# A change to a kernel

A Trainium2 kernel in raw Bass. Each change is traced through the code before it is run; then its result is given, and at the end why.

## The inputs

From the reference program:

~~~python
D_MODEL = 1024
BATCH = 1
SEQ = 256
DEPTH = 2
CTX_LEN = 256
GRID_W = 64
N_HEADS = 8
QK_NOPE = 64
QK_ROPE = 32
QK_DIM = QK_NOPE + QK_ROPE
V_DIM = 64
Q_LORA = 384
KV_LORA = 256
ROPE_BASE = 10000.0
Q_BLOCK = 128
ATTN_W = N_HEADS * V_DIM
ATTN_SCALE = QK_DIM ** -0.5
POOL_WINDOWS = (2, 4, 8, 16)
POOL_GROUPS = 4
POOL_GC = 128
POOL_W = POOL_GROUPS * POOL_GC
FFT_GROUPS = 4
FFT_GC = 128
FFT_W = FFT_GROUPS * FFT_GC
N_BRANCH = 3
OFF_Q = 0
OFF_KV = OFF_Q + Q_LORA
OFF_KR = OFF_KV + KV_LORA
OFF_POOL = OFF_KR + QK_ROPE
OFF_FFT = OFF_POOL + POOL_W
OFF_GATE = OFF_FFT + FFT_W
IN_COLS = OFF_GATE + N_BRANCH * D_MODEL
D_FF = 2816
N_EXPERTS = 8
TOP_K = 2
D_FF_EXPERT = 2816
N_DENSE = (DEPTH + 1) // 2
N_MOE = DEPTH // 2
EPS = 1e-6
kernel_name = "hybrid_mla_pool_fourier_moe_dit"
_drawn_inputs = setup_inputs
def setup_inputs(seed: int = 0) -> dict:
    key = jax.random.key(seed)
    ks = iter(jax.random.split(key, 40))
    D = D_MODEL
    def nrm(shape, scale):
        return jax.random.normal(next(ks), shape, jnp.float32) * scale
    def gain(shape):
        return 1.0 + nrm(shape, 0.02)
    return {
        'x': nrm((BATCH, SEQ, D), 1.0),
        'c': nrm((BATCH, D), 1.0),
        'ctx': nrm((BATCH, CTX_LEN, D), 1.0),
        'c_ctx': nrm((D,), 1.0),
        'w_mod': nrm((DEPTH, D, 6 * D), 0.5 * D ** -0.5),
        'b_mod': nrm((DEPTH, 6 * D), 0.02),
        'g_norm1': gain((DEPTH, D)),
        'w_in': nrm((DEPTH, D, IN_COLS), D ** -0.5),
        'b_gate': nrm((DEPTH, N_BRANCH * D), 0.02),
        'g_q': gain((DEPTH, Q_LORA)),
        'w_uq': nrm((DEPTH, Q_LORA, N_HEADS, QK_DIM), Q_LORA ** -0.5),
        'g_kv': gain((DEPTH, KV_LORA)),
        'w_ukv': nrm((DEPTH, KV_LORA, N_HEADS, QK_NOPE + V_DIM), KV_LORA ** -0.5),
        'w_pool': nrm((DEPTH, POOL_GROUPS, POOL_GC, POOL_GC), POOL_GC ** -0.5),
        's_pool': 1.0 + nrm((DEPTH, POOL_W), 0.1),
        'w_oa': nrm((DEPTH, ATTN_W, D), ATTN_W ** -0.5),
        'w_ob': nrm((DEPTH, POOL_W, D), POOL_W ** -0.5),
        'w_oc': nrm((DEPTH, FFT_W, D), FFT_W ** -0.5),
        'w_out': nrm((DEPTH, D, D), D ** -0.5),
        'g_norm2': gain((DEPTH, D)),
        'ffn_w1': nrm((N_DENSE, D, D_FF), D ** -0.5),
        'ffn_w3': nrm((N_DENSE, D, D_FF), D ** -0.5),
        'ffn_w2': nrm((N_DENSE, D_FF, D), D_FF ** -0.5),
        'moe_router': nrm((N_MOE, D, N_EXPERTS), D ** -0.5),
        'moe_bias': nrm((N_MOE, N_EXPERTS), 0.01),
        'moe_w1': nrm((N_MOE, N_EXPERTS, D, D_FF_EXPERT), D ** -0.5),
        'moe_w3': nrm((N_MOE, N_EXPERTS, D, D_FF_EXPERT), D ** -0.5),
        'moe_w2': nrm((N_MOE, N_EXPERTS, D_FF_EXPERT, D), D_FF_EXPERT ** -0.5),
        'g_final': gain((D,)),
    }
def setup_inputs(seed=0):
    import zlib
    import numpy as np
    out = dict(_drawn_inputs(seed))
    spreads = {}
    factors = {'ctx': 3.38,
     'g_norm1': 5.706,
     'b_gate': 8.0,
     'g_q': 8.0,
     'g_kv': 8.0,
     'g_norm2': 3.626,
     'moe_bias': 3.604,
     'g_final': 2.732}
    for name, (base, spread) in spreads.items():
        noise = np.random.default_rng([zlib.crc32(name.encode()), seed]).standard_normal(out[name].shape)
        drawn = base * np.exp(spread * noise) if base else spread * noise
        out[name] = __import__('jax').numpy.asarray(drawn.astype(out[name].dtype))
    for name, factor in factors.items():
        out[name] = (out[name] * factor).astype(out[name].dtype)
    return out
~~~

## The kernel

This version passes the check below. Parts that the changes do not touch are left out, as marked.

~~~python
import concourse.bass as bass
from concourse import mybir
from concourse.alu_op_type import AluOpType as ALU
ACT = mybir.ActivationFunctionType
F32 = mybir.dt.float32
F32R = mybir.dt.float32r
I32 = mybir.dt.int32
U32 = mybir.dt.uint32
AX = mybir.AxisListType.X
P = 128
D = 1024
KD = D // P
SEQ = 256
T = 2 * SEQ
DEPTH = 2
HEADS = 8
NOPE = 64
ROPE = 32
# ... lines 19 to 22 left out
KQ = Q_LORA // P
KKV = KV_LORA // P
# ... lines 25 to 35 left out
MODS = 6 * KD
# ... lines 37 to 45 left out
DENSE_SPLIT = 2
# ... lines 47 to 54 left out
BESIDE = 2 * KD
# ... lines 56 to 61 left out
LINE = 512
# ... lines 63 to 72 left out
CHUNKS = len(HWS)
# ... lines 74 to 76 left out
DOWNS = [[(0, b) for b in range(8)], [(1, b) for b in range(6)], [(1, 6)] + [(2, b) for b in range(7)]]
# ... lines 78 to 93 left out
    at = UNITS * x - len(DOWNS[-1]) // 2 if x else 0
# ... lines 95 to 104 left out
    for at, kind, c in expert_steps(x):
# ... lines 106 to 114 left out
    for layer in range(DEPTH):
# ... lines 116 to 133 left out
class Walk:
    def __init__(self):
        self.first, self.place, at, ends = {}, {}, 0, set()
# ... lines 137 to 160 left out
    def units_up_to(self, *key):
        return self.first[key + ("end",)] // SPLIT_BLOCKS + 1
EARLY_MODS = 2 * KD
GC = 512
GT = GC // P
GROUP_UNITS = KD // 2
EARLY_GROUPS = EARLY_MODS // GT
# ... lines 168 to 188 left out
    for layer in range(DEPTH):
# ... lines 190 to 224 left out
    for layer in range(DEPTH):
# ... lines 226 to 247 left out
def build(nc, A):
    walk = Walk()
# ... lines 250 to 258 left out
        def take(self, name, shape, dtype=F32):
            size = 4
            for n in shape[1:]:
                size *= n
            if size >= LINE:
                self.line()
            t = nc.alloc_sbuf_tensor_at(name, shape, dtype, offset=self.at)
            self.at = -(-(self.at + size) // 32) * 32
            assert self.at <= end, (name, self.at - end)
            return t
    fixed = Region(base)
    xT = fixed.take("xT", [P, KD, T])
    y_rows = Region(base).take("y_rows", [P, KD, T], F32R)
    ones = fixed.take("ones", [P, P])
    ident = fixed.take("ident", [P, P])
    iota = fixed.take("iota", [P, P])
    before = fixed.take("before", [P, P])
# ... lines 276 to 279 left out
    mod = fixed.take("mod", [P, DEPTH, 2, MODS])
    b_mod = fixed.take("b_mod", [P, DEPTH, MODS])
    gains = fixed.take("gains", [P, 2 * DEPTH + 1, KD])
    coef = fixed.take("coef", [P, 2 * DEPTH, 2, KD])
# ... lines 284 to 321 left out
    dense.at = tables_at + 18 * LINE
# ... lines 323 to 330 left out
    h_hi = dense.take("h_hi", [P, KD, T], F32R)
    h_lo_at = dense.at
    h_lo = dense.take("h_lo", [P, KD, T], F32R)
# ... lines 334 to 350 left out
    ym_hi = Region(free + KB * T * 4).take("ym_hi", [P, KD, T], F32R)
    nr = Region(free)
# ... lines 353 to 361 stand in the diff
        return {"n1_0": sq_ends, "fin": sq_fin}.get(tag, sq_between)
    def square_slot(tag, k):
        if tag == "fin":
            return k
        return 0 if k == 0 else 1 + (k - 1) % 2
    mw_b = Region(nr.at).take("mw_b", [P, EARLY_UNITS // 2, 2, GC])
    m_rows = Region(end // LINE * LINE - EARLY_GROUPS * GC * 4).take("m_rows", [P, EARLY_GROUPS * GC])
# ... lines 369 to 371 left out
    pick = on_crow.take("pick", [P, 2])
# ... lines 373 to 412 left out
    nr.line()
    o_fin = nc.alloc_sbuf_tensor_at("o_fin", [P, KD, SEQ], F32, offset=nr.at)
    junk = {
        "in": Region(br_at + 2 * KB * T * 4).take("junk_in", [P, D]),
        "gate": Region(rt_at).take("junk_gate", [P, D]),
        "upu": Region(dw_at).take("junk_ffn", [P, D]),
# ... lines 419 to 427 stand in the diff
            sems[name] = nc.alloc_semaphore(name)
        return sems[name]
# ... lines 430 to 455 left out
    def halves(layer, n):
        per = 2 * BESIDE // len(items(layer))
        return [divmod(i, 2) for i in range(per * n, per * (n + 1))]
    norms = [("n1_0", 0), ("n2_0", 0), ("n1_1", 0), ("n2_1", SEQ), ("fin", SEQ)]
# ... lines 460 to 470 left out
        return ps[5 + k % 3]
    def last_used(p):
        return passed("e_used", p) + STAGE + MOE_UNITS
    def bank(tag):
        return ps[0 if tag == "fin" else 6]
# ... lines 476 to 487 stand in the diff
        return (KD - 2) * nth(tag) + k
    SPLIT_BESIDE = {"n2_0": ("out", 0, KD - 1), "n1_1": ("down", 1, KD - 1)}
    EARLY_CONSTS = 6
    TABLES = 9
    FLUSH_TILES = [EARLY_MODS] + [EARLY_MODS + flush_units(i) for i in range(3)]
    assert FLUSH_TILES[0] >= 2 * KD and FLUSH_TILES[1] >= 3 * KD and FLUSH_TILES[2] >= 5 * KD and FLUSH_TILES[3] == MODS
    assert EARLY_MODS + flush_units(3) == DEPTH * MODS
# ... lines 495 to 497 left out
    def _(sp):
# ... lines 499 to 519 left out
        for k in range(0, KD, 2):
            sp.dma_start(xT[:, k:k + 2, :], A["x"][:, k:k + 2, :]).then_inc(S(f"x_in{k // 4}"), 16)
# ... lines 522 to 536 left out
        for at, (kind, n) in enumerate(load_order(walk, direct_at)):
# ... lines 538 to 551 left out
        def experts(p):
            unit_of = [0]
            for w in range(MOE_UNITS):
                x, n, cols = unit_at(w)
# ... lines 556 to 560 left out
                sp.dma_start(estage[:, LANDING[w % STAGE], 0:cols], rows.rearrange("a p n -> p (a n)")).then_inc(S(f"e_in{w % STAGE}"), 16)
# ... lines 562 to 572 left out
    def _(act):
        split_at = [0]
        def split_hi(upto):
            while split_at[0] < min(upto, walk.units):
                u = split_at[0]
                act.wait_ge(S(f"split_in{u % DENSE_STAGE}"), 16 * (u // DENSE_STAGE + 1))
                if u >= DENSE_SPLIT:
                    act.wait_ge(S("walked"), walk.unit(u - DENSE_SPLIT))
                act.activation(whi[:, u % DENSE_SPLIT, :, :], stage[:, u % DENSE_STAGE, :].rearrange("p (b c) -> p b c", c=P), ACT.Copy)\
                    .then_inc(S("hi_done"), 1)
                split_at[0] += 1
        def square(tag, first, k):
            if tag == "n1_0":
                if k % 4 == 0:
# ... lines 587 to 599 stand in the diff
            act.activation(std[:, 0:n // P], var[:, 0:n // P], ACT.Sqrt).then_inc(S("norm_std"), 1)
        def norm(tag, first):
            n = T - first
            if tag != "n1_0":
                root(tag, first)
            if tag == "fin":
                for n, k in enumerate((0, 1, 4, 5)):
                    act.wait_ge(S("fin_nt"), n // 2 + 1)
                    act.activation(o_fin[:, k, :], nt[:, n // 2, n % 2 * SEQ:n % 2 * SEQ + SEQ], ACT.Copy,
                                   scale=gains[:, 2 * DEPTH, k:k + 1]).then_inc(S("out_a"), 1)
# ... lines 610 to 645 stand in the diff
        act.wait_ge(S("cond_in"), 16)
        act.activation(cond_t[:, :, :], cond_in[:, :, :], ACT.Tanh, scale=0.5).then_inc(S("cond_t"), 1)
        def row_tanh(times):
            act.wait_ge(S(f"cond_rows{times}"), 16)
            act.activation(crow[:, :, :], gw[:, :, :], ACT.Tanh, scale=0.5).then_inc(S("crow_t"), 1)
        for layer in range(DEPTH):
            lc = c0(layer)
            if layer == 0:
                for k in range(KD):
                    square("n1_0", 0, k)
# ... lines 656 to 662 left out
            for j, name in enumerate(TILES):
# ... lines 664 to 667 left out
                act.wait_ge(S("walked"), walk.tile("in", layer, j))
# ... lines 669 to 697 left out
            def pooled(g):
                act.wait_ge(S("pool_full"), earlier("pool_full", layer) + g + 1)
                act.activation(br[:, 1, g, lc:T], pool_bank(g)[:, 0:T - lc], ACT.Copy,
                               scale=s_pool[:, layer, g:g + 1]).then_inc(S("br_b"), 1)
# ... lines 702 to 726 left out
            per = len(todo) // HEADS
            def exps(n):
                _, _, keys = todo[n]
# ... lines 730 to 732 left out
                act.activation(prob[:, n % 2, 0:keys], ps[2 + n % 2][:, 0:keys], ACT.Exp, scale=SCALE,
                               bias=stat[:, 1, n % 4:n % 4 + 1], accum_out=stat[:, 2, n % 4:n % 4 + 1])\
                    .then_inc(S("prob"), 1)
            def probs_t(n):
                _, _, keys = todo[n]
# ... lines 738 to 741 left out
            def gate_tanh(m):
# ... lines 743 to 749 left out
                act.activation(gate[:, 0:T - lc], ps[0][:, 0:T - lc], ACT.Tanh, scale=0.5,
                               bias=half_b[:, layer, b * KD + j:b * KD + j + 1]).then_inc(S("gate"), 1)
# ... lines 752 to 769 left out
            def merged_hi(j):
                act.wait_ge(S("y_add"), earlier("y_add", layer) + KD + j + 1)
                act.activation(ym_hi[:, j, lc:T], yacc[:, j, lc:T], ACT.Copy, scale=0.5).then_inc(S("y_hi"), 1)
# ... lines 773 to 784 left out
            else:
                root("n2_1", lc)
            if layer == 0:
                def hidden_hi(i):
                    act.wait_ge(S("fu"), i + 1)
                    if i >= USLOTS:
                        act.wait_ge(S("walked"), walk.tile("down", 0, KD - 1))
                    act.activation(u_hi[:, i % USLOTS, :], fu[:, i % 2, :], ACT.Copy).then_inc(S("u_hi"), 1)
                for half, ks in enumerate(DOWN):
                    for i in ks:
# ... lines 795 to 801 stand in the diff
                        split_hi(walk.units_up_to("upu", i) + 2)
                        hidden_hi(i)
                    for j in range(KD):
                        split_hi(walk.units_up_to("down", half, j) + 1)
                        if half == 1:
                            square("n1_1", 0, j)
        for n in range(4):
            act.wait_ge(S("ht_full"), n + 1)
            act.wait_ge(S("norm_rstd"), nth("n2_1") + 1)
            act.activation(htok_hi[:, n % 2, n // 2 * 512:n // 2 * 512 + 512], ps[n][:, :], ACT.Copy, scale=rstd[:, n % 2:n % 2 + 1])\
                .then_inc(S("htok_hi"), 1)
        def experts(p):
            used = S("e_used")
            def gathered(b):
                for k in range(KD):
                    act.wait_ge(S("gt_full"), passed("gt_full", p) + KD * b + k + 1)
                    act.activation(xg[:, :, k, :], gather_bank(k)[:, 0:BATCH * SLOTS].rearrange("p (e s) -> p e s", s=SLOTS), ACT.Identity,
                                   bias=mod[:, 1, 1, 3 * KD + k:3 * KD + k + 1], scale=coef[:, 3, 1, k:k + 1]).then_inc(S("xg"), 1)
            def turned_selects(b):
                for q in range(2):
                    act.wait_ge(S("st_full"), passed("st_full", p) + 3 * b + q + 1)
                    x = BATCH * b + 2 * q
                    act.activation(selT[0:SLOTS, x:x + 2, :], ps[5 + q][0:SLOTS, :].rearrange("p (e t) -> p e t", t=SEQ), ACT.Copy).then_inc(S("selT"), 1)
                act.wait_ge(S("st_full"), passed("st_full", p) + 3 * b + 3)
                act.activation(w_slot[0:SLOTS, BATCH * b:BATCH * b + BATCH], ps[7][0:SLOTS, 0:BATCH], ACT.Copy).then_inc(S("w_slot"), 1)
            def rows_hi(e, x, v0, upto):
# ... lines 828 to 834 left out
                act.activation(y_rows[0:n, 0:2, 0:SEQ], ps[3][0:n, :].rearrange("p (a c) -> p a c", a=2), ACT.Copy, scale=slot).then_inc(S("y_hi_e"), 1)
                act.wait_ge(S("y_d"), passed("y_d", p) + parts_before(x))
                act.activation(y_rows[0:n, 2:4, 0:SEQ], y_d[0:n, :].rearrange("p (a c) -> p a c", a=2), ACT.Copy, scale=slot).then_inc(S("y_hi_e"), 1)
# ... lines 838 to 870 left out
        def last_rows_hi(p, tag, n):
# ... lines 872 to 877 left out
            act.activation(y_rows[0:rows, 2:4, 0:SEQ], y_d[0:rows, :].rearrange("p (a c) -> p a c", a=2), ACT.Copy, scale=slot).then_inc(S(f"{tag}_hi"), 1)
# ... lines 879 to 889 left out
    def _(dve):
        split_at = [0]
        def split_lo(upto):
            while split_at[0] < min(upto, walk.units):
                u = split_at[0]
                dve.wait_ge(S("hi_done"), u + 1)
                dve.tensor_tensor(wlo[:, u % DENSE_SPLIT, :, :], stage[:, u % DENSE_STAGE, :].rearrange("p (b c) -> p b c", c=P),
                                  whi[:, u % DENSE_SPLIT, :, :], ALU.subtract).then_inc(S("lo_done"), 1)
                split_at[0] += 1
        def inverse_root(tag, first):
            n = T - first
            dve.wait_ge(S("norm_ss"), summed(tag))
# ... lines 902 to 916 stand in the diff
            dve.tensor_tensor(sq[:, 0, 0:n], sq[:, 0, 0:n], sq[:, square_slot(tag, k), 0:n], ALU.add).then_inc(S("norm_add"), 1)
        def norm(tag, first):
# ... lines 919 to 926 stand in the diff
                    for k in (4 * g + 2, 4 * g + 3):
# ... lines 928 to 965 stand in the diff
                if (layer, i, s) == (1, 1, 0):
                    dve.sem_inc(S("norm_coef"), 1)
                    continue
                dve.scalar_tensor_tensor(coef[:, 2 * layer + i, s, :], mod[:, layer, s, at:at + KD], 1.0,
                                         gains[:, 2 * layer + i, :], ALU.add, ALU.mult)\
                    .then_inc(S("norm_coef"), 1)
        def early_mods(half):
            dve.wait_ge(S("mod_turned"), 2 * half + 2)
            cols = slice(GT * half, GT * half + GT)
            rows = ps[7][:, 0:2 * EARLY_MODS].rearrange("p (i j s) -> p i j s", s=2, i=2)
            bias = b_mod[:, 0, 0:EARLY_MODS].rearrange("p (i j) -> p i j", i=2)
            for s in (0, 1):
                to = mod[:, 0, s, 0:EARLY_MODS].rearrange("p (i j) -> p i j", i=2)
                dve.tensor_tensor(to[:, :, cols], rows[:, :, cols, s], bias[:, :, cols], ALU.add).then_inc(S("mods"), 1)
            dve.wait_ge(S("mods"), 2 * half + 2)
            for s in (0, 1):
                dve.scalar_tensor_tensor(coef[:, 0, s, cols], mod[:, 0, s, KD + GT * half:KD + GT * half + GT], 1.0, gains[:, 0, cols],
                                         ALU.add, ALU.mult).then_inc(S("norm_coef" if half else "first_coef"), 1)
        def mods(layer, first, last):
            dve.wait_ge(S("mod_unit"), unit[0])
            for s in (0, 1):
                upto = min(last, 2 * KD) if layer == 1 and s == 0 else last
# ... lines 988 to 1025 left out
        for layer in range(DEPTH):
# ... lines 1027 to 1093 left out
            per = len(todo) // HEADS
# ... lines 1095 to 1106 left out
            def row_max(n):
                _, _, keys = todo[n]
# ... lines 1109 to 1113 left out
            def normalise(n):
                _, _, keys = todo[n]
# ... lines 1116 to 1128 left out
            def merge(m):
# ... lines 1130 to 1136 left out
                else:
                    added = earlier("y_add", layer) + (j if b == 2 else KD + j)
# ... lines 1139 to 1174 left out
            if layer == 1:
                r_in = [(r_coef, coef[:, 3, 1, :]), (r_mod, mod[:, 1, 1, 3 * KD:4 * KD])]
                for to, by in r_in:
                    dve.tensor_tensor(to[:, :, :], router[:, :, :], by.unsqueeze(2).to_broadcast([P, KD, EXPERTS]), ALU.mult).then_inc(S("first_coef"), 1)
                dve.wait_ge(S("first_coef"), 4)
                dve.tensor_reduce(r_sum[:, :], r_mod[:, :, :].rearrange("p k e -> p e k"), AX, ALU.add).then_inc(S("first_coef"), 1)
# ... lines 1181 to 1188 left out
            for j in range(KD):
# ... lines 1190 to 1192 left out
                if layer == DEPTH - 1 and j == 0:
                    dve.wait_ge(S("z_full"), DEPTH + 1)
                    dve.tensor_tensor(r_const[:, :], ps[7][:, 0:EXPERTS], r_bias[:, :], ALU.add).then_inc(S("first_coef"), 1)
                to_split = split_at[0] < walk.units
                split_lo(walk.units_up_to("out", layer, j) + 1)
                if layer == DEPTH - 1 and to_split and split_at[0] == walk.units:
                    dve.wait_ge(S("lo_done"), walk.units)
# ... lines 1200 to 1202 left out
                dve.wait_ge(S("walked"), walk.tile("out", layer, j))
                for s in streams(layer):
                    at = s * SEQ
# ... lines 1206 to 1211 stand in the diff
                    mods(0, FLUSH_TILES[1], FLUSH_TILES[2])
                    dve.wait_ge(S("mods"), 8)
                    coefs(0, 1)
                if layer == DEPTH - 1 and j == KD - 1:
                    dve.wait_ge(S("x_mix"), earlier("x_mix", layer) + KD)
                    dve.sem_inc(S("e_used"), FREED[2])
            if layer == 0:
                norm("n2_0", lc)
            else:
                inverse_root("n2_1", lc)
            if layer == 0:
                for half, ks in enumerate(DOWN):
                    for i in ks:
                        split_lo(walk.units_up_to("upu", i) + 1)
                        dve.wait_ge(S("ft"), i + 1)
                        dve.wait_ge(S("walked"), walk.tile("upu", i))
# ... lines 1228 to 1237 left out
                    for j in range(KD):
                        split_lo(walk.units_up_to("down", half, j) + 1)
                        if half == 1 and j >= 2:
                            add_square("n1_1", 0, j - 1)
                        dve.wait_ge(S("walked"), walk.tile("down", half, j))
                        if half == 1:
                            dve.wait_ge(S("x_ffn"), j + 1)
                        for s in (0, 1):
                            at = s * SEQ
# ... lines 1247 to 1252 stand in the diff
                dve.wait_ge(S("mods"), 12)
                coefs(1, 0)
# ... lines 1255 to 1260 left out
        def token_low(n):
            dve.wait_ge(S("htok_hi"), n + 1)
            dve.scalar_tensor_tensor(htok_lo[:, n % 2, n // 2 * 512:n // 2 * 512 + 512], ps[n][:, :], rstd[:, n % 2:n % 2 + 1],
                                     htok_hi[:, n % 2, n // 2 * 512:n // 2 * 512 + 512], ALU.mult, ALU.subtract).then_inc(S("htok_lo"), 1)
        dve.wait_ge(S("lg_full"), 1)
        dve.wait_ge(S("norm_rstd"), nth("n2_1") + 1)
        dve.wait_ge(S("first_coef"), 6)
# ... lines 1268 to 1276 left out
        dve.tensor_tensor(rt_w[:, :, 0:1], rt_top[:, :, 1:2], rt_top[:, :, 0:1], ALU.subtract).then_inc(S("rt_diff"), 1)
# ... lines 1278 to 1326 left out
        def experts(p):
# ... lines 1328 to 1354 left out
            def gated(c_, x, c):
                cc, n, tiles = x * CHUNKS + c, HWS[c], TILES_AT[x]
                for t in range(tiles):
                    dve.wait_ge(S("et"), passed("et", p) + tiles_before(x, c) + t + 1)
                    cols = slice(t * n, (t + 1) * n)
# ... lines 1360 to 1392 left out
        def last_rows_lo(p, tag, n):
# ... lines 1394 to 1398 left out
            dve.scalar_tensor_tensor(y_rows[0:rows, 4:6, 0:SEQ], ps[3][0:rows, :].rearrange("p (a c) -> p a c", a=2), slot,
                                     y_rows[0:rows, 0:2, 0:SEQ], ALU.mult, ALU.subtract).then_inc(S(f"{tag}_lo"), 1)
            dve.wait_ge(S(f"{tag}_yd"), n + 1)
            dve.wait_ge(S(f"{tag}_hi"), 2 * n + 2)
            dve.scalar_tensor_tensor(y_rows[0:rows, 6:8, 0:SEQ], y_d[0:rows, :].rearrange("p (a c) -> p a c", a=2), slot,
                                     y_rows[0:rows, 2:4, 0:SEQ], ALU.mult, ALU.subtract).then_inc(S(f"{tag}_lo"), 1)
# ... lines 1405 to 1421 left out
        norm("fin", SEQ)
    @block.gpsimd
    def _(pool):
        def load_mods(first, last):
            for u in range(first, last):
                if u >= 2:
                    pool.wait_ge(S("mod_unit"), u - 1)
                pool.dma_start(gw[:, u % 2, :], A["mods"][u]).then_inc(S(f"mod_in{u % 2}"), 16)
# ... lines 1430 to 1436 stand in the diff
                pool.wait_ge(S("crow"), 1)
            n = [0]
# ... lines 1439 to 1442 left out
            for g in range(GROUPS):
# ... lines 1444 to 1463 left out
                pool.tensor_tensor(middle, dst, middle, ALU.subtract).then_inc(S("mixed"), 1)
# ... lines 1465 to 1471 left out
    def _(pe):
        at = [0]
        def block_passes(out, key, k, rhs_hi, rhs_lo, first, last):
# ... lines 1475 to 1479 left out
            hi, lo = whi[:, u % DENSE_SPLIT, i, :], wlo[:, u % DENSE_SPLIT, i, :]
# ... lines 1481 to 1501 left out
        def early_turn(g):
            pe.wait_ge(S("m_rows"), g + 1)
            if g == 2:
                pe.wait_ge(S("mods"), 2)
            for i in range(GT):
                j = early_tile(g, i)
                ins = pe.matmul(ps[7][:, 2 * j:2 * j + 2], m_rows[:, g * GC + i * P:g * GC + (i + 1) * P], pick[:, :], start=True, stop=True)
            ins.then_inc(S("mod_turned"), 1)
        def sum_squares(tag, first, k, begin, end):
            tiles = (T - first) // P
            for t in range(tiles):
                ins = pe.matmul(bank(tag)[:, t:t + 1], squares(tag)[:, square_slot(tag, k), t * P:(t + 1) * P], ones[:, 0:1],
                                start=(begin and t == 0), stop=(end and t == tiles - 1))
            return ins
# ... lines 1516 to 1527 stand in the diff
        pe.wait_ge(S("cond"), 5)
        pe.wait_ge(S("ones_in"), 16 * 2)
        keep_clock(0, 30)
        early_rows(0)
        added_squares("n1_0", 0)
        keep_clock(0, 6)
        everywhere("n1_0", 0)
# ... lines 1535 to 1539 left out
        for layer in range(DEPTH):
            lc = c0(layer)
            for b, (j, k) in enumerate(TOGETHER[2 * layer][1]):
# ... lines 1543 to 1545 left out
                if layer == 0 and b == KD:
                    keep_clock(2, 6)
                    early_rows(3)
# ... lines 1549 to 1555 stand in the diff
                if j < WIDE + 2:
                    pe.wait_ge(S("in_evac"), earlier("in_evac", layer) + j - WIDE + 1)
# ... lines 1558 to 1561 left out
                for k in range(KD):
                    block_passes(in_bank(j)[:, 0:T - a], ("in", layer, j), k, h_hi[:, k, a:T], h_lo[:, k, a:T], k == 0, k == KD - 1)
                if j == LSS_AT:
                    pe.wait_ge(S("kr"), earlier("kr", layer) + 4)
                    for i in range(KKV + KQ):
                        s0 = 0 if i < KKV else lc
                        first, last = i in (0, KKV), i in (KKV - 1, KKV + KQ - 1)
# ... lines 1569 to 1653 left out
            per = len(todo_a) // HEADS
# ... lines 1655 to 1669 left out
            def turn(n):
                _, _, keys = todo_a[n]
# ... lines 1672 to 1742 left out
            def token_rows(k):
                if k == 0:
                    pe.wait_ge(S("first_coef"), 6)
# ... lines 1746 to 1756 left out
            for j in range(KD):
                if j < 2:
                    pe.wait_ge(S("pT"), earlier("pT", layer) + len(todo_a))
                else:
                    pe.wait_ge(S("x_mix"), earlier("x_mix", layer) + j - 1)
# ... lines 1762 to 1767 left out
            if layer == 1:
                pe.wait_ge(S("x_mix"), earlier("x_mix", layer) + KD - 1)
                token_rows(KD - 2)
                keep_clock(4, 1)
                pe.wait_ge(S("x_mix"), earlier("x_mix", layer) + KD)
                token_rows(KD - 1)
                added_squares("n2_1", lc)
                keep_clock(4, CLOCK_ROUTE[0])
            if layer == 0:
                keep_clock(7, 5)
                added_squares("n2_0", lc)
                keep_clock(7, 4)
                everywhere("n2_0", lc)
                keep_clock(7, 12)
                for half, ks in enumerate(DOWN):
                    if half == 0:
# ... lines 1784 to 1790 stand in the diff
                            continue
                        pe.wait_ge(S("fu"), i - 1)
                        for w in range(2):
                            for k in range(KD):
                                block_passes(ps[2 * w + i % 2][:, :], (("upg", "upu")[w], i), k, h_hi[:, k, :], h_lo[:, k, :], k == 0, k == KD - 1)
                    for j in range(KD):
                        if half == 0 and j < 2:
                            pe.wait_ge(S("x_mix"), KD)
                        else:
                            pe.wait_ge(S("x_ffn"), KD * half + j - 1)
                        for n, i in enumerate(ks):
                            if j == 0:
                                pe.wait_ge(S("u_lo"), i + 1)
                            block_passes(ps[4 + j % 2][:, :], ("down", half, j), n, u_hi[:, i % USLOTS, :], u_lo[:, i % USLOTS, :], n == 0, n == len(ks) - 1)
                keep_clock(7, 5)
                added_squares("n1_1", 0)
                keep_clock(7, 4)
                everywhere("n1_1", 0)
                keep_clock(7, 12)
        pe.wait_ge(S("mask"), 1)
        pe.matmul(ps[4][:, 0:EXPERTS], ones[:, :], mask[:, 0, :], start=True, stop=False)
        pe.matmul(ps[4][:, 0:EXPERTS], ones[:, :], mask[:, 1, :], start=False, stop=True).then_inc(S("most_full"), 1)
        pe.matmul(ps[7][:, 32:40], before[:, :], mask[:, 0, :], start=True, stop=True)
        pe.matmul(ps[7][:, 40:48], before[:, :], mask[:, 1, :], start=True, stop=False)
        pe.matmul(ps[7][:, 40:48], ones[:, :], mask[:, 0, :], start=False, stop=True).then_inc(S("cnt_full"), 1)
        keep_clock(5, CLOCK_ROUTE[1])
        def experts(p):
# ... lines 1818 to 1870 left out
            def down(v0, w, d, x):
                tiles = TILES_AT[x]
                for u in range(len(DOWNS[d]) // 2):
                    rows = landed(v0, w + u)
                    two = DOWNS[d][2 * u:2 * u + 2]
                    first, last = (d, u) == (0, 0), d == CHUNKS - 1 and u == len(DOWNS[d]) // 2 - 1
# ... lines 1877 to 1938 left out
        def last_scatter(tag, n):
            rows = SLOTS_AT[EXPERTS - 1]
            for k4 in range(KD // 2):
                if k4 % 2 == 0:
                    pe.wait_ge(S(f"{tag}_lo"), 2 * n + k4 // 2 + 1)
                for i in range(2):
                    kk = 2 * k4 + i
                    o = ps[(5, 6, 7, 1)[k4]][:, i * SEQ:(i + 1) * SEQ]
                    at = kk % 2 * P
                    pe.matmul(o, y_rows[0:rows, kk // 2, at:at + P], selT[0:rows, EXPERTS - 1, :], start=True, stop=False)
# ... lines 1949 to 1955 stand in the diff
        most_r = []
        experts(0)
# ... lines 1958 to 1961 left out
        keep_clock(2, 6)
# ... lines 1963 to 1970 left out
def _constants():
    import numpy as np
    t = np.arange(SEQ)
    half = ROPE // 2
# ... lines 1975 to 1998 left out
    out = {
        "ones": np.ones((P, P)), "ident": np.eye(P), "iota": np.tile(np.arange(P), (P, 1)),
# ... lines 2001 to 2004 left out
def layout(i):
# ... lines 2006 to 2012 left out
    def cols(v):
# ... lines 2014 to 2021 left out
        at = {"kv": off_kv, "q": 0, "fft": off_fft, "pool": off_pool}[name[:-1]] + g * P
        return w[:, at:at + P]
    split = []
    for key, _ in split_stream():
# ... lines 2026 to 2034 left out
        elif kind in ("upg", "upu"):
# ... lines 2036 to 2049 left out
        kind, layer = key[0], key[1]
# ... lines 2051 to 2074 left out
    both = np.stack([i["moe_w1"][0], i["moe_w3"][0]], axis=0).reshape(2, EXPERTS, KD, P, FF)
# ... lines 2076 to 2109 left out
~~~

## The check

Each version is built for the chip and then run in the instruction-level simulator with its race detector on. The run must end, and the outputs must be finite and agree with the reference within bounds. A version can fail by a data race, a semaphore race, a deadlock, NaN or inf, wrong values, a read of memory that it has not written, or a refusal by the build. The simulator fills memory that was never written with NaN and refuses most reads of bytes that still belong to an earlier tile.

## Change 1, to the kernel above

~~~diff
--- before.py
+++ after.py
@@ -353,9 +353,7 @@
     var = nr.take("var", [P, T // P])
     std = nr.take("std", [P, T // P])
     rstd = nr.take("rstd", [P, T // P])
-    diag = nr.take("diag", [P, T // P, P])
-    nt = nr.take("nt", [P, 2, T])
-    hf = nr.take("hf", [P, KD, SEQ])
+    nt = nr.take("nt", [P, 4, T])
     sq_between = Region(h_lo_at + 2 * LINE).take("sq_between", [P, 3, T])
     sq_fin = Region(phase).take("sq_fin", [P, KD, SEQ])
     def squares(tag):
@@ -419,9 +417,8 @@
     }
     junk["out"], junk["down"] = junk["gate"], junk["upu"]
     ps = [nc.alloc_psum_tensor(f"ps{b}", [P, 512], F32) for b in range(8)]
-    def hslot(k, n):
-        slots = KD * SEQ // n
-        return hf[:, :, :].rearrange("p k t -> p (k t)")[:, (k % slots) * n:(k % slots) * n + n]
+    def stream_cols(s):
+        return slice(s * SEQ, (s + 1) * SEQ)
     sems = {}
     def S(name):
         if name not in sems:
@@ -476,12 +473,13 @@
     def nth(tag):
         return [t for t, _ in norms].index(tag)
     def spread(tag):
-        return [t for t, _ in norms if t != "n2_1"].index(tag)
-    def shared(tag, k):
-        return k % 2 == 1 and tag in ("n1_0", "n2_0", "n1_1")
-    def scaled(tag, k):
-        per = KD * 3 // 2
-        return per * nth(tag) + 2 * (k + 1) - (k + 1) // 2
+        return 2 * [t for t, _ in norms if t != "n2_1"].index(tag)
+    def split_half(tag, k, s):
+        return 2 * (KD * nth(tag) + k) + s + 1
+    def squared(tag, k):
+        return (KD + 1) * nth(tag) + k + 1
+    def two_parts(tag, k):
+        return tag in SPLIT_BESIDE and k == KD - 1
     def summed(tag):
         return 1 + nth(tag)
     def added(tag, k):
@@ -587,13 +585,21 @@
                     act.wait_ge(S(f"x_in{k // 4}"), 16 * 2)
             elif tag == "fin":
                 act.wait_ge(S("fn_add"), k + 1)
+            elif two_parts(tag, k):
+                act.wait_ge(S("norm_add"), added(tag, k - 2))
+                act.wait_ge(S("x_part"), nth(tag))
+                act.activation(squares(tag)[:, square_slot(tag, k), 0:SEQ], xT[:, k, 0:SEQ], ACT.Square).then_inc(S("norm_sq"), 1)
+                act.wait_ge(S("x_ffn" if tag == "n1_1" else "x_mix"), (2 if tag == "n1_1" else 1) * KD)
+                act.activation(squares(tag)[:, square_slot(tag, k), SEQ:T], xT[:, k, SEQ:T], ACT.Square).then_inc(S("norm_sq"), 1)
+                return
             elif tag == "n1_1":
                 act.wait_ge(S("x_ffn"), KD + k + 1)
             else:
                 act.wait_ge(S("x_mix"), KD * int(tag[3]) + k + 1)
             if k >= 3 and tag != "fin":
                 act.wait_ge(S("norm_add"), added(tag, k - 2))
-            act.activation(squares(tag)[:, square_slot(tag, k), 0:T - first], xT[:, k, first:T], ACT.Square).then_inc(S("norm_sq"), 1)
+            act.activation(squares(tag)[:, square_slot(tag, k), 0:T - first], xT[:, k, first:T], ACT.Square)\
+                .then_inc(S("norm_sq"), 2 if k == KD - 1 else 1)
         def root(tag, first):
             n = T - first
             act.wait_ge(S("norm_var"), nth(tag) + 1)
@@ -610,36 +616,20 @@
                 return
             i = int(tag[1]) - 1
             layer = int(tag[3])
-            parts = [(s, s * SEQ - first) for s in (0, 1) if s * SEQ >= first]
-            slots = KD * SEQ // n
             def hi(k):
-                act.wait_ge(S("norm_hf"), scaled(tag, k))
-                if shared(tag, k):
-                    act.wait_ge(S("norm_hf2"), KD // 2 * nth(tag) + k // 2 + 1)
-                act.activation(h_hi[:, k, first:T], hslot(k, n), ACT.Copy).then_inc(S("norm_hhi"), 1)
-            if tag == "n1_0":
-                act.wait_ge(S("first_coef"), 2)
-            else:
-                act.wait_ge(S("norm_coef"), 2 * nth(tag) + 2)
-            if tag in SPLIT_BESIDE:
-                split_hi(walk.units_up_to(*SPLIT_BESIDE[tag]) + 2)
+                for s in (0, 1):
+                    cols = stream_cols(s)
+                    act.wait_ge(S("norm_nt"), split_half(tag, k, s))
+                    act.activation(h_hi[:, k, cols], nt[:, k % 4, cols], ACT.Identity,
+                                   bias=mod[:, layer, s, 3 * i * KD + k:3 * i * KD + k + 1]).then_inc(S("norm_hhi"), 1)
             for k in range(KD):
                 if tag == "n1_0" and k == KD // 2:
-                    hi(k - 1)
                     row_copy(2)
                     split_hi(DENSE_SPLIT)
                     row_copy(3)
-                    act.wait_ge(S("norm_coef"), 2)
-                act.wait_ge(S("norm_nt"), KD * nth(tag) + k + 1)
-                if k >= slots:
-                    act.wait_ge(S("norm_hlo"), KD * nth(tag) + k - slots + 1)
-                for s, at in parts[:1] if shared(tag, k) else parts:
-                    act.activation(hslot(k, n)[:, at:at + SEQ], nt[:, k % 2, at:at + SEQ], ACT.Identity,
-                                   bias=mod[:, layer, s, 3 * i * KD + k:3 * i * KD + k + 1],
-                                   scale=coef[:, 2 * layer + i, s, k:k + 1]).then_inc(S("norm_hf"), 1)
-                if k >= 1 and not (tag == "n1_0" and k == KD // 2):
-                    hi(k - 1)
-            hi(KD - 1)
+                hi(k)
+                if tag in SPLIT_BESIDE and k == 2:
+                    split_hi(walk.units_up_to(*SPLIT_BESIDE[tag]) + 2)
         def row_copy(g):
             act.wait_ge(S("mod_rows"), g + 1)
             act.activation(m_rows[:, g * GC:(g + 1) * GC], ps[2 + g][:, :], ACT.Copy).then_inc(S("m_rows"), 1)
@@ -795,7 +785,7 @@
                         split_hi(walk.units_up_to("upu", i) + 1)
                         act.wait_ge(S("walked"), walk.tile("upg", i))
                         if i == 0:
-                            act.wait_ge(S("norm_hlo"), KD * nth("n2_0") + KD)
+                            act.wait_ge(S("norm_hlo"), split_half("n2_0", KD - 1, 1))
                         if i >= 2:
                             act.wait_ge(S("fu"), i - 1)
                         act.activation(ft[:, i % 2, :], ps[i % 2][:, :], ACT.Silu).then_inc(S("ft"), 1)
@@ -902,15 +892,9 @@
             dve.tensor_scalar(var[:, 0:n // P], bank(tag)[:, 0:n // P], 1.0 / D, EPS, ALU.mult, ALU.add).then_inc(S("norm_var"), 1)
             dve.wait_ge(S("norm_std"), 1 * nth(tag) + 1)
             dve.reciprocal(rstd[:, 0:n // P], std[:, 0:n // P]).then_inc(S("norm_rstd"), 1)
-            if tag == "n2_1":
-                return
-            dve.wait_ge(S("norm_rstd"), 1 * nth(tag) + 1)
-            for t in range(n // P):
-                ins = dve.tensor_scalar(diag[:, t, :], ident[:, :], rstd[:, t:t + 1], None, ALU.mult)
-            ins.then_inc(S("norm_diag"), 1)
         def add_square(tag, first, k):
             n = T - first
-            dve.wait_ge(S("norm_sq"), KD * nth(tag) + k + 1)
+            dve.wait_ge(S("norm_sq"), squared(tag, k))
             if k >= 2:
                 dve.wait_ge(S("norm_add"), added(tag, k - 1))
             sq = squares(tag)
@@ -919,8 +903,8 @@
             n = T - first
             if tag != "n1_0":
                 inverse_root(tag, first)
-            dve.wait_ge(S("norm_all"), spread(tag) + 1)
             if tag == "fin":
+                dve.wait_ge(S("norm_all"), spread(tag) + 1)
                 for g in range(2):
                     dve.tensor_tensor(nt[:, g, :].rearrange("p (a t) -> p a t", a=2), xT[:, 4 * g:4 * g + 2, SEQ:T],
                                       bank(tag)[:, 0:SEQ].unsqueeze(1).to_broadcast([P, 2, SEQ]), ALU.mult).then_inc(S("fin_nt"), 1)
@@ -928,38 +912,37 @@
                         dve.scalar_tensor_tensor(o_fin[:, k, :], xT[:, k, SEQ:T], gains[:, 2 * DEPTH, k:k + 1], bank(tag)[:, 0:SEQ],
                                                  ALU.mult, ALU.mult).then_inc(S("out_d"), 1)
                 return
+            layer, i = int(tag[3]), int(tag[1]) - 1
+            def scaled(k):
+                if k >= 4:
+                    dve.wait_ge(S("norm_hlo"), split_half(tag, k - 4, 1))
+                for s in (0, 1):
+                    cols = stream_cols(s)
+                    if k == 0:
+                        dve.wait_ge(S("norm_all"), spread(tag) + s + 1)
+                    dve.scalar_tensor_tensor(nt[:, k % 4, cols], xT[:, k, cols], coef[:, 2 * layer + i, s, k:k + 1], ps[6][:, cols],
+                                             ALU.mult, ALU.mult).then_inc(S("norm_nt"), 1)
             def lo(k):
-                dve.wait_ge(S("norm_hhi"), KD * nth(tag) + k + 1)
-                dve.tensor_tensor(h_lo[:, k, first:T], hslot(k, n), h_hi[:, k, first:T], ALU.subtract)\
-                    .then_inc(S("norm_hlo"), 1)
-            layer, i = int(tag[3]), int(tag[1]) - 1
-            def second_half(k):
-                if k >= 4:
-                    dve.wait_ge(S("norm_hlo"), KD * nth(tag) + k - 3)
-                dve.wait_ge(S("norm_nt"), KD * nth(tag) + k + 1)
-                dve.tensor_scalar(hslot(k, n)[:, SEQ:T], nt[:, k % 2, SEQ:T], coef[:, 2 * layer + i, 1, k:k + 1],
-                                  mod[:, layer, 1, 3 * i * KD + k:3 * i * KD + k + 1], ALU.mult, ALU.add).then_inc(S("norm_hf2"), 1)
+                for s in (0, 1):
+                    cols = stream_cols(s)
+                    dve.wait_ge(S("norm_hhi"), split_half(tag, k, s))
+                    dve.scalar_tensor_tensor(h_lo[:, k, cols], nt[:, k % 4, cols], mod[:, layer, s, 3 * i * KD + k:3 * i * KD + k + 1],
+                                             h_hi[:, k, cols], ALU.add, ALU.subtract).then_inc(S("norm_hlo"), 1)
+            if tag == "n1_0":
+                dve.wait_ge(S("first_coef"), 2)
+            else:
+                dve.wait_ge(S("norm_coef"), 2 * nth(tag) + 2)
             for k in range(KD):
                 if tag == "n1_0" and k == KD // 2:
-                    lo(k - 2)
-                    lo(k - 1)
                     split_lo(DENSE_SPLIT)
                     early_mods(1)
-                if k >= 2:
-                    dve.wait_ge(S("norm_hf"), scaled(tag, k - 2))
-                    if shared(tag, k):
-                        dve.wait_ge(S("norm_hf2"), KD // 2 * nth(tag) + (k - 1) // 2)
-                dve.tensor_tensor(nt[:, k % 2, 0:n], xT[:, k, first:T], ps[6][:, 0:n], ALU.mult).then_inc(S("norm_nt"), 1)
-                if k >= 2 and not (tag == "n1_0" and k // 2 == KD // 4):
-                    lo(k - 2)
-                if shared(tag, k):
-                    second_half(k)
-                if tag == "n1_0" and k == 1:
+                    dve.wait_ge(S("norm_coef"), 2)
+                scaled(k)
+                lo(k)
+                if tag == "n1_0" and k == 0:
                     split_lo(1)
-                if tag in SPLIT_BESIDE and k == 2:
+                if tag in SPLIT_BESIDE and k == 3:
                     split_lo(walk.units_up_to(*SPLIT_BESIDE[tag]) + 2)
-            lo(KD - 2)
-            lo(KD - 1)
         def coefs(layer, i):
             for s in (0, 1):
                 at = (3 * i + 1) * KD
@@ -1206,6 +1189,8 @@
                     ins = dve.scalar_tensor_tensor(xT[:, j, at:at + SEQ], ps[4 + j % 2][:, at - lc:at - lc + SEQ],
                                                    mod[:, layer, s, 2 * KD + j:2 * KD + j + 1],
                                                    xT[:, j, at:at + SEQ], ALU.mult, ALU.add)
+                    if s == 0 and j == KD - 1:
+                        ins.then_inc(S("x_part"), 1)
                 ins.then_inc(S("x_mix"), 1)
                 mod_units("out", layer, j)
                 if ("out", layer, j) == MOD_FLUSH[1]:
@@ -1247,6 +1232,8 @@
                             ins = dve.scalar_tensor_tensor(xT[:, j, at:at + SEQ], ps[4 + j % 2][:, at:at + SEQ],
                                                            mod[:, 0, s, 5 * KD + j:5 * KD + j + 1],
                                                            xT[:, j, at:at + SEQ], ALU.mult, ALU.add)
+                            if s == 0 and half == 1 and j == KD - 1:
+                                ins.then_inc(S("x_part"), 1)
                         ins.then_inc(S("x_ffn"), 1)
                         mod_units("down", half, j)
                 mods(1, 0, MODS)
@@ -1430,7 +1417,7 @@
         before_windows = flush_units(0)
         for layer in range(DEPTH):
             s0 = streams(layer)[0]
-            pool.wait_ge(S("norm_hlo"), KD * nth(f"n1_{layer}") + KD)
+            pool.wait_ge(S("norm_hlo"), split_half(f"n1_{layer}", KD - 1, 1))
             pool.memset(pool_in[:, :, :, :], 0.0).then_inc(S("pads"), 1)
             if layer == 0:
                 pool.wait_ge(S(f"early_in{EARLY_GROUPS - 1}"), 16 * GROUP_UNITS)
@@ -1516,12 +1503,20 @@
         def added_squares(tag, first):
             pe.wait_ge(S("norm_add"), added(tag, KD - 2))
             sum_squares(tag, first, 0, True, False)
-            pe.wait_ge(S("norm_sq"), KD * nth(tag) + KD)
-            sum_squares(tag, first, KD - 1, False, True).then_inc(S("norm_ss"), 1)
+            last = squares(tag)[:, square_slot(tag, KD - 1), :]
+            for t in range((T - first) // P):
+                if t == 0:
+                    pe.wait_ge(S("norm_sq"), squared(tag, KD - 1))
+                if t == 2:
+                    pe.wait_ge(S("norm_sq"), squared(tag, KD))
+                ins = pe.matmul(bank(tag)[:, t:t + 1], last[:, t * P:(t + 1) * P], ones[:, 0:1], start=False, stop=(t == (T - first) // P - 1))
+            ins.then_inc(S("norm_ss"), 1)
         def everywhere(tag, first):
-            pe.wait_ge(S("norm_diag"), spread(tag) + 1)
-            pe.matmul(bank(tag)[:, 0:T - first], ones[:, :], diag[:, 0:(T - first) // P, :].rearrange("p t c -> p (t c)"), start=True, stop=True)\
-                .then_inc(S("norm_all"), 1)
+            pe.wait_ge(S("norm_rstd"), nth(tag) + 1)
+            for t in range((T - first) // P):
+                ins = pe.matmul(bank(tag)[:, t * P:(t + 1) * P], rstd[:, t:t + 1].to_broadcast([P, P]), ident[:, :], start=True, stop=True)
+                if t % 2 == 1:
+                    ins.then_inc(S("norm_all"), 1)
         def keep_clock(b, n):
             for _ in range(n):
                 pe.matmul(ps[b][:, 0:P], ones[:, :], ident[:, :], start=True, stop=True)
@@ -1549,7 +1544,7 @@
                 if layer == 0 and b == KD + 2:
                     early_turn(2)
                     early_turn(3)
-                pe.wait_ge(S("norm_hlo"), KD * nth(f"n1_{layer}") + k + 1)
+                pe.wait_ge(S("norm_hlo"), split_half(f"n1_{layer}", k, 1))
                 block_passes(in_bank(j)[:, 0:T - a], ("in", layer, j), k, h_hi[:, k, a:T], h_lo[:, k, a:T], k == 0, k == KD - 1)
             for j in range(WIDE, NT):
                 a = tile_c0(layer, j)
@@ -1784,7 +1779,7 @@
                         pe.wait_ge(S("o_used"), KD * BRANCHES)
                         for n, k in TOGETHER[1][1]:
                             i, w = divmod(n, 2)
-                            pe.wait_ge(S("norm_hlo"), KD * nth("n2_0") + k + 1)
+                            pe.wait_ge(S("norm_hlo"), split_half("n2_0", k, 1))
                             block_passes(ps[2 * w + i][:, :], (("upg", "upu")[w], i), k, h_hi[:, k, :], h_lo[:, k, :], k == 0, k == KD - 1)
                     for i in ks:
                         if i < 2:
@@ -1949,7 +1944,7 @@
                     ins = pe.matmul(o, y_rows[0:rows, 4 + kk // 2, at:at + P], selT[0:rows, EXPERTS - 1, :], start=False, stop=True)
                 ins.then_inc(S(f"{tag}_sc"), 1)
         def last_squares(k):
-            pe.wait_ge(S("norm_sq"), KD * nth("fin") + k + 1)
+            pe.wait_ge(S("norm_sq"), squared("fin", k))
             ins = sum_squares("fin", SEQ, k, k == 0, k == KD - 1)
             if k == KD - 1:
                 ins.then_inc(S("norm_ss"), 1)
~~~

### Trace

1. Hunks in order:
- Layout: `diag` and `hf` go; `nt` becomes `[P, 4, T]`.
- `hslot` becomes `stream_cols`.
- Counters: `spread` doubles; `split_half`, `squared` and `two_parts` are new.
- `square`: tile 7 of `n2_0` and `n1_1` is squared in two halves behind the new `x_part`; elsewhere the last square adds 2 to `norm_sq`.
- ACT `norm`: `h_hi` comes from `nt` plus a bias, per stream; `split_hi` moves behind k = 2.
- ACT FFN: the `norm_hlo` wait is renumbered.
- DVE `inverse_root`: loses `diag`. `add_square`: new count.
- DVE `norm`: `scaled` and `lo` per stream; reads `ps[6]` by halves, waiting on `norm_all`.
- DVE `out` and `down`: raise `x_part`.
- Pool: wait renumbered.
- PE `added_squares`: splits the last tile. `everywhere`: four matmuls into `bank(tag)`, with `norm_all` after t = 1 and t = 3.
- PE waits renumbered, in `last_squares` too.

2. Space. `nt` takes 4*512*4 = 8192 bytes. Before, `diag` 2048, `nt` 4096 and `hf` 8192 made 14336. The region shrinks by 6144 bytes, and `mw_b` and `o_fin` follow `nr.at` downwards, still after `nt`. `fin` uses only `nt[:, 0:2]`. The region as a whole does not grow.

3. `norm_sq`. Is every wait reachable? `squared(tag, k)` = 9*nth + k + 1. Ordinary tags add 7 ones and a 2, which is 9. Split tags add 7 ones and two halves, also 9. `n2_1` starts at 27 and ends at 36; `fin` tile 7 waits for 44 and the counter goes 43 to 45. Only ACT increments it. An increment of 2 on a compute instruction is less usual: the Trainium skill's overview says compute semaphores step by 1. The printed kernel uses a larger step only in `sem_inc(S("e_used"), FREED[2])`. A small refusal risk stays.

4. `x_part`. The `out` loop of layer 0 raises it to 1 at j = 7, s = 0; `down` half 1 raises it to 2. The waits are nth("n2_0") = 1 and nth("n1_1") = 2. `lc = c0(layer)` is SEQ in layer 1, judged by `("n2_1", SEQ)`, so stream 0 would not run there; a further increment would come after both waits anyway. The first half reads `xT[:, 7, 0:SEQ]` while DVE writes columns SEQ:T: disjoint bytes.

5. Square slots. Tile 7 lands in slot 1 + 6 % 2 = 1, last read by add 5. The split path waits `added(tag, 5)` before its first write, so the slot is free. PE reads columns 0:256 at t = 0, 1 after `squared(tag, 7)` and the rest at t = 2 after `squared(tag, KD)`. With `n2_1` there are two tiles and the +2 covers both.

6. `everywhere`, values. The stationary operand is `rstd[:, t:t+1].to_broadcast([P, P])`, the moving one `ident`: out[m, n] = sum over k of rstd[k] * ident[k, n] = rstd[n]. That is what `ones` times `diag` gave. A zero-step stationary operand stays on dim 0 for its partitions. PE waits `norm_rstd` nth + 1, one reciprocal per tag, so `rstd` is written. A later `start=True` clears bits in the bank and not data; no column accumulates over two matmuls.

7. `norm_all` counts. `spread` is 0, 2, 4, 6 for `n1_0`, `n2_0`, `n1_1`, `fin`. The first three add 2 each and `fin` 1, total 7, which is `spread("fin") + 1`.

8. Removed waits on coefficients. ACT no longer waits `first_coef` or `norm_coef`. DVE does, before any `norm_nt`, and the coefficients follow a wait on `mods`; ACT waits `split_half` on `norm_nt`, so `mod` is ordered for the bias. In `n1_0`, k = 4, `early_mods(1)` runs and `norm_coef` reaches 2 before `scaled(4)`.

9. Can ACT and DVE lock? DVE does scaled(k), then lo(k), which waits for hi(k); hi(k) waits only for scaled(k). `nt` slot k % 4 is rewritten at k = 4 after lo(0). At k = 4 of `n1_0`, lo(3) has finished, so PE's tiles with k < 4 can run, as they could when lo(2) and lo(3) were flushed there. `split_lo(1)` at k = 0 needs unit 0's high part; previously ACT could not reach its k = 4 split before DVE passed that call, so the part is made earlier. `SPLIT_BESIDE`: hi(2), split_hi, hi(3), and DVE splits after lo(3): no cycle.

10. Operands. `scaled` has one PSUM tensor, `ps[6]`, and SBUF `xT`; `lo` reads only SBUF. (nt + mod) - h_hi is the intended remainder. `norm_hlo` gains 16 per tag, and `split_half("n2_0", 7, 1)` = 32 matches.

11. The early half of `ps[6]`. `everywhere` increments at `if t % 2 == 1`, so the first comes from t = 1, when t = 2 and t = 3 still have to write `bank(tag)[:, 256:512]`. `bank` gives `ps[6]` for `n2_0`. DVE at k = 0, s = 0 waits `spread(tag) + 1` and then reads `ps[6][:, 0:256]` over all partitions. Does anything order that read after t = 3? The wait for `spread + 2` comes only before the s = 1 instruction.

12. Size. `ps[6]` is `[P, 512]` F32, 2048 bytes, exactly one bank. The Trainium skill's PSUM page says a TensorE write and a VectorE read in the same bank and quadrant collide even on disjoint columns, and that the hardware does not arbitrate. So disjoint halves are no protection.

13. Per tag. In `n1_0`, DVE waits `first_coef` 2, which depends on early turns from PE; their place lies in left-out lines, so that tag may be closed. In `n2_0` the `norm_coef` wait for 4 is on DVE's own `coefs(0, 1)`, done during the `out` loop, so it holds nothing back. PE issues t = 2 right after t = 1, and DVE is released by t = 1. `n1_1` is the same. The old single matmul signalled once for the whole bank and had no such overlap.

14. Is the bank rule kept elsewhere? `early_turn` has `if g == 2: pe.wait_ge(S("mods"), 2)`, which holds PE off bank 7 while DVE reads other columns. That matches a kernel ordered by bank.

15. Weighing. Counts, values, space and waits close. The unordered pair is DVE's first `scaled(0)` read and PE's t = 2, 3 writes into bank 6, in `n2_0` at the latest. A bank conflict is forecast; the increment of 2 is a lesser build risk.

Verdict before the run: it fails with a data race (chance of passing: 27 in 100).

### Result

The version failed with a data race.

~~~text
PsumBankConflict: PSUM bank conflict (core 0): DVE READ(ps6) and the earlier PE WRITE(ps6) both use PSUM bank 6, partitions 0-31, and nothing orders them: the earlier instruction is PE instruction #1647 and engine DVE is only synchronized with PE instructions through #1645.
Prior Instruction I-13948 :  PE Matmult out=[dt.float32@ps6_set+384:[[512, 128], [1, 128]]] in=[dt.float32@ident_52_set:[[128, 128], [1, 128]], dt.float32@rstd_111_set+3:[[4, 128], [0, 128]]] start_tensor_calc=True stop_tensor_calc=True tile_size=(128, 128) tile_position=(0, 0)  update:S[norm_all]++1
Current Instruction I-9383 : DVE TensorScalarPtr wait:S[norm_all]>=3 out=[dt.float32@nt_112_set:[[2048, 128], [1, 256]]] in=[dt.float32@xT_49_set:[[4096, 128], [1, 256]], dt.float32@coef_62_set+16:[[64, 128], [1, 1]], dt.float32@ps6_set:[[512, 128], [1, 256]]] op0=AluOpType.mult reverse0=False op1=AluOpType.mult reverse1=False apply_transpose=False is_tensor_scalar_addr=False is_scalar_tensor_tensor=True is_tensor_tensor_scan=False negate_second_output=False  update:S[norm_nt]++1
~~~

## Trying a fix

Steps 11 to 13 found it. The message's DVE wait, norm_all>=3, is `n2_0` with s = 0; PE #1647, writing ps6+384 from rstd+3, is t = 3, while DVE is ordered only through #1645. Its first bank 6 read must wait for the second increment.

~~~diff
--- before.py
+++ after.py
@@ -920,5 +920,5 @@
                     cols = stream_cols(s)
                     if k == 0:
-                        dve.wait_ge(S("norm_all"), spread(tag) + s + 1)
+                        dve.wait_ge(S("norm_all"), spread(tag) + 2)
                     dve.scalar_tensor_tensor(nt[:, k % 4, cols], xT[:, k, cols], coef[:, 2 * layer + i, s, k:k + 1], ps[6][:, cols],
                                              ALU.mult, ALU.mult).then_inc(S("norm_nt"), 1)
~~~

With `spread(tag) + 2`, the first read in `n1_0`, `n2_0` and `n1_1` follows t = 3, the last write of `everywhere`. PE needs nothing from DVE between t = 1 and t = 3, so no cycle arises, and the counts stand, `fin` at 7 included. The s = 1 wait merely repeats. The remaining risk is a later fault that the early stop hid, for instance in the shifted `o_fin` or the order of left-out users; that is the smaller weight. Chance of passing: 85 in 100.

The patched version passed the check.

The check passes with one changed wait, and no second fault shows; the patched version was not run on a chip. The patch cures the fault: DVE's first read now follows all four writes to bank 6. It gives up DVE's read of the first half while PE fills the second; in `n1_0`, `n2_0` and `n1_1` no wait uses the first increment by itself now, and `fin` has only one. The "must" of the try is stricter than the rule: making PE wait for DVE's first read before t = 2 would also order the pair, and halves in different banks would not conflict.

## Why change 1 failed

The deciding rule, in the message and on the Trainium skill's PSUM page, counts bank and 32-partition quadrant, so disjoint columns do not separate PE's write from DVE's read. Before the change one matmul wrote the whole bank and carried the single increment, which protected every read.

A chip is exposed too: that page measured a TensorE write overlapping a VectorE access at disjoint columns of one bank as `PSUM_COLLISION`, with colliding reads mostly wrong.

The trace in hindsight. Steps 11 to 13 decided it: the half-bank signal, the bank rule, and the finding that `n2_0` has no other wait holding DVE back.

Step 3's "uses a larger step only in" can hold for compute semaphores alone, since printed DMAs use `then_inc(..., 16)`; that `FREED[2]` is larger than 1 is not shown, as its value is not printed. Its doubt about the increment of 2 is settled for this check, since the patched version keeps that increment and builds.

Step 13 rests on left-out lines for `n1_0`, as does step 9 for where unit 0's high part is made. That `n1_1` races as well was not run; the patched wait covers it with the same line.

To carry over. When one matmul filling a PSUM bank is split into several with an early semaphore increment, check whether the reader released by it touches a bank and quadrant that later matmuls still write; disjoint columns do not separate them. While the halves share a bank and quadrant, each read has to be ordered with every write there, for example by waiting for the last write.
